# A change to a kernel

A Trainium2 kernel in raw Bass. Each change is traced through the code before it is run; then its result is given, and at the end why.

## The inputs

From the reference program:

~~~python
D_MODEL = 1024
BATCH = 1
SEQ = 256
DEPTH = 2
GRID_W = 64
CTX_LEN = 256
D_SSM = 512
SSM_GROUP = 16
N_SSM_GROUPS = D_SSM // SSM_GROUP
SSM_STATE = 64
D_CONV = 512
CONV_WIDTH = 31
CONV_PAD = CONV_WIDTH // 2
D_MIX = D_SSM + D_CONV
D_IN = D_SSM + 2 * D_CONV
D_FF = 2816
N_EXPERTS = 8
TOP_K = 2
D_FF_EXPERT = 2816
N_MOD = 6
EPS = 1e-6
DT_MIN = 1e-3
DT_MAX = 1e-1
kernel_name = "hybrid_s5_conformer_moe_dit"
~~~

The reference program's inputs, by name, type and shape:

~~~text
x: float32 [1, 256, 1024]
c: float32 [1, 1024]
ctx: float32 [1, 256, 1024]
c_ctx: float32 [1024]
w_ada: float32 [2, 1024, 6144]
b_ada: float32 [2, 6144]
g_pre_mix: float32 [2, 1024]
g_post_mix: float32 [2, 1024]
g_pre_ffn: float32 [2, 1024]
g_post_ffn: float32 [2, 1024]
w_in: float32 [2, 1024, 1536]
ssm_lam_re: float32 [2, 2, 32, 64]
ssm_lam_im: float32 [2, 2, 32, 64]
ssm_log_dt: float32 [2, 2, 32]
ssm_b_re: float32 [2, 2, 32, 64, 16]
ssm_b_im: float32 [2, 2, 32, 64, 16]
ssm_c_re: float32 [2, 2, 32, 16, 64]
ssm_c_im: float32 [2, 2, 32, 16, 64]
ssm_d: float32 [2, 512]
ssm_w_glu: float32 [2, 512, 512]
ssm_b_glu: float32 [2, 512]
conv_w: float32 [2, 31, 512]
conv_b: float32 [2, 512]
conv_ln_g: float32 [2, 512]
conv_ln_b: float32 [2, 512]
w_out: float32 [2, 1024, 1024]
ffn_w_gate: float32 [1, 1024, 2816]
ffn_w_up: float32 [1, 1024, 2816]
ffn_w_down: float32 [1, 2816, 1024]
moe_w_router: float32 [1, 1024, 8]
moe_b_router: float32 [1, 8]
moe_w_gate: float32 [1, 8, 1024, 2816]
moe_w_up: float32 [1, 8, 1024, 2816]
moe_w_down: float32 [1, 8, 2816, 1024]
~~~

## The kernel

This version passes the check below. Parts that the changes do not touch are left out, as marked.

~~~python
from contextlib import ExitStack
import concourse.bass as bass
from concourse import mybir
ALU = mybir.AluOpType
ACT = mybir.ActivationFunctionType
AX_X = mybir.AxisListType.X
F32 = mybir.dt.float32
I32 = mybir.dt.int32
U32 = mybir.dt.uint32
P = 128
HP = 64
TWO_PI = 6.283185307179586
# ... lines 13 to 18 left out
def hybrid_backbone(nc, x, c, ctx_in, c_ctx, w_ada, b_ada, g_pre_mix, g_post_mix, g_pre_ffn, g_post_ffn, w_in,
# ... lines 20 to 22 left out
    _, S, D = x.shape
    T = 2 * S
    L = w_ada.shape[0]
    KC = D // P
    DS = ssm_d.shape[1]
    MC = DS // P
    G, NS, GH = b_re.shape[2:]
# ... lines 30 to 34 left out
    CW = conv_w.shape[1]
    PAD = CW // 2
    FF = ffn_gate.shape[2]
    FN = FF // P
# ... lines 39 to 42 left out
    LAT = slice(S, T)
    ALL = slice(0, T)
    assert (S, D, L, DS, G, NS, GH, FN) == (256, 1024, 2, 512, 32, 64, 16, 22) and FE == FF
    with ExitStack() as stack:
        sems = {}
        def sem(name):
            if name not in sems:
                sems[name] = stack.enter_context(nc.semaphore(name))
            return sems[name]
# ... lines 52 to 54 left out
        aT = sb("aT", [P, KC, T])
# ... lines 56 to 60 left out
        ps = stack.enter_context(nc.psum_tensor("ps", [P, 8, 512], F32))
        def view(start, dims, names):
            size = 1
            for d in dims:
                size *= d
            return work[:, start:start + size].rearrange(f"p ({names}) -> p {names}", **dict(zip(names.split(), dims)))
# ... lines 67 to 75 left out
        T1 = view(14848, [G, 4, GH], "g i h")
        U = view(16896, [G, NJ], "g j")
        GO = view(16896, [MC, T], "m t")
# ... lines 79 to 92 left out
        hid = view(4608, [FN, T], "f t")
# ... lines 94 to 115 left out
        ones = sb("ones", [P, P])
        before = sb("before", [P, P])
        eyeh = sb("eyeh", [P, GH])
        eps_t = sb("eps_t", [P, 1])
        vT = sb("vT", [P, 112])
# ... lines 121 to 128 left out
        a1 = sb("a1", [P, 2, 64])
# ... lines 130 to 138 left out
        sq = sb("sq", [P, 2, T])
        std = sb("std", [P, T])
        rstd = sb("rstd", [P, T])
        sg = sb("sg", [P, 2, T])
# ... lines 143 to 191 left out
        def exchanged(l, m):
            return aT[:, MC + m, LAT if l else ALL].rearrange("p (i t) -> p i t", t=S)
        xin = aT[:, :, :].rearrange("p k t -> p (k t)").rearrange("p (i n) -> p i n", i=4)
        def slot(n):
# ... lines 196 to 201 stand in the diff
        def add_block(l, u, b):
            at["ada", l, u, b] = len(steps)
            steps.append([(0, 2, NU, w_ada[l, 2 * P * b:2 * P * b + 2 * P, NU * u:NU * u + NU]
                           .rearrange("(k p) n -> p k n", p=P))])
            used.append(("ada_done", BLOCKS * UNITS.index((l, u)) + b + 1))
# ... lines 207 to 212 left out
        for l in range(L):
            at["in", l] = len(steps)
            steps += [[cols(w_in[l], 512 * i, 512 * i + 512)] for i in range(3)]
            used += [(f"u_done{l}", 4), (f"vg_done{l}", MC), (f"vg_done{l}", MC)]
# ... lines 217 to 221 left out
            at["glu", l] = len(steps)
            steps += [[cols(w_glu[l], 0, DS)]]
            used += [(f"glu_done{l}", MC)]
            at["out", l] = len(steps)
            steps += [[cols(w_out[l], 512 * i, 512 * i + 512)] for i in range(2)]
# ... lines 227 to 236 stand in the diff
                add_unit(*UNITS[4])
        grouped = {at["glu", l]: w_glu[l] for l in range(L)}
        grouped.update({at["out", l] + i: w_out[l][:, 512 * i:512 * i + 512] for l in range(L) for i in range(2)})
        landed = []
        per_slot = [0, 0, 0]
        for n, s in enumerate(steps):
            per_slot[n % 3] += 16 * (len(s) if n not in grouped else MC + (grouped[n].shape[0] > DS))
            landed.append(per_slot[n % 3])
# ... lines 245 to 248 left out
        def weights(n, i=0):
            a, k, w, _ = steps[n][i]
            return slot(n)[:, a:a + k * w].rearrange("p (k w) -> p k w", k=k)
# ... lines 252 to 260 left out
        NC = len(CHUNK)
# ... lines 262 to 267 left out
        def width(i):
# ... lines 269 to 313 left out
        def _(sp):
            def load(n):
                if n >= 3:
                    name, count = used[n - 3]
                    sp.wait_ge(sem(name), count)
                if n in grouped:
                    src = by_group(grouped[n][0:DS], 0)
                    for k in range(MC):
                        sp.dma_start(weights(n)[:, k, :], src[k // 2, k % 2]).then_inc(sem(f"ring_in{n % 3}"), 16)
                    if grouped[n].shape[0] > DS:
                        sp.dma_start(weights(n)[:, MC:KC, :], grouped[n][DS:].rearrange("(k p) n -> p k n", p=P))\
                            .then_inc(sem(f"ring_in{n % 3}"), 16)
                    return
                for i, (_, _, _, src) in enumerate(steps[n]):
                    sp.dma_start(weights(n, i), src).then_inc(sem(f"ring_in{n % 3}"), 16)
# ... lines 329 to 335 left out
            sp.dma_start(rows_z[:, 2], lam_re.rearrange("l d (q a) p -> (l d q) (a p)", a=2)).then_inc(r, 16)
            sp.dma_start(rows_z[:, 3], lam_im.rearrange("l d (q a) p -> (l d q) (a p)", a=2)).then_inc(r, 16)
            sp.dma_start(load_dt, log_dt.rearrange("l d (q a) -> (l d q) a", a=2)).then_inc(r, 16)
            sp.dma_start(load_d, ssm_d.rearrange("l (g h) -> g l h", h=GH)).then_inc(r, 16)
            sp.dma_start(rows_v[96:96 + KC], c_ctx.rearrange("(c p) -> c p", p=P)).then_inc(r, 16)
            sp.dma_start(rows_v[96 + KC:96 + 2 * KC], c[0].rearrange("(c p) -> c p", p=P)).then_inc(r, 16)
            for i, src in enumerate((ctx_in, x)):
                sp.dma_start(xin[:, 2 * i:2 * i + 2, :], src[0].rearrange("(i p) n -> p i n", p=P)).then_inc(sem("x_in"), 16)
            def load_k(l, h, qq):
                n = 4 * l + 2 * h + qq
                R = R_of[qq]
                sp.wait_ge(sem("r_ready"), n + 1)
                if 2 * l + h:
                    sp.wait_ge(sem("y_chunks"), 2 * (2 * l + h))
# ... lines 350 to 356 left out
            k_after = {at["ada", 0, 1, 0]: [(0, 0, 0), (0, 0, 1)],
                       at["ada", 0, 2, 3]: [(0, 1, 0), (0, 1, 1)],
                       at["ada", 1, 2, 0]: [(1, 0, 0), (1, 0, 1)],
                       at["glu", 1]: [(1, 1, 0), (1, 1, 1)]}
            sp.wait_ge(sem("rows_in"), 16 * 13)
            sp.wait_ge(sem("more_rows_in"), 16 * 4)
            for n in range(len(steps)):
                load(n)
                if n == BLOCKS - 2:
                    sp.dma_start(early, w_ada[0, 2 * P * (BLOCKS - 1):2 * P * BLOCKS, 0:NU].rearrange("(k p) n -> p k n", p=P))\
                        .then_inc(sem("early_in"), 16)
                if n == at["in", 0]:
# ... lines 369 to 376 stand in the diff
                def load(n, i, src):
                    if n >= NBUF:
                        sp.wait_ge(sem("block_used"), n - NBUF + 1)
                    sp.dma_start(wblock(n)[:, :, 0:src.shape[2]], src.rearrange("e (k p) n -> p (e k) n", p=P))\
# ... lines 381 to 401 left out
            sp.wait_ge(sem("ftok_turned"), 4)
            sp.wait_ge(sem("ranked"), 1)
# ... lines 404 to 407 left out
            sp.wait_ge(sem("routed"), 1)
# ... lines 409 to 411 left out
            for i in range(2):
                sp.wait_ge(sem("rows_out"), i + 1)
                sp.dma_start(out[0, i * P:(i + 1) * P, :], hT[:, 4 * i:4 * i + 4, 0:S]).then_inc(sem("out_done"), 16)
            sp.wait_ge(sem("out_done"), 32)
        @block.gpsimd
        def _(pool):
# ... lines 418 to 424 left out
            pool.memset(ones[:], 1.0).then_inc(n, 1)
# ... lines 426 to 428 left out
            def load_c(l):
                for i, w in enumerate((c_re, c_im)):
# ... lines 431 to 437 left out
            pool.affine_select(out=before[:], in_=ones[:], compare_op=ALU.is_gt, fill=0.0, base=0,
                               pattern=[[1, P]], channel_multiplier=-1).then_inc(n, 1)
# ... lines 440 to 446 stand in the diff
                      allow_small_or_imprecise_dtypes=True).then_inc(sem("slots_counted"), 1)
            for k in range(KC):
# ... lines 449 to 451 left out
        def _(act):
# ... lines 453 to 468 left out
            act.activation(sc[:, :, 0:2].rearrange("p k s -> p s k"), vT[:, 96:112].rearrange("p (s k) -> p s k", s=2),
                           ACT.Silu).then_inc(sem("silu_c"), 1)
            for k in range(KC):
                act.wait_ge(sem("x_turned"), k + 1)
                act.activation(hT[:, k, :], ps[:, 3 + k % 4, :], ACT.Copy).then_inc(sem("x_copied"), 1)
# ... lines 474 to 477 left out
            def spread_in(l, h, qq, banks):
                n = quarter(l, h, qq)
                for i in range(4):
                    act.wait_ge(sem("w_turned"), 4 * n + i + 1)
                    act.activation(Wst[:, i // 2, i % 2, 4 * qq:4 * qq + 4, :],
                                   ps[:, banks[i], :].rearrange("p (q x) -> p q x", q=4), ACT.Copy).then_inc(sem("w_copied"), 1)
                for i in range(4):
                    d, r_ = i // 2, i % 2
                    b = Bb[:, r_, d, HQ * h + 4 * qq:HQ * h + 4 * qq + 4, :].rearrange("p q (s h) -> p q s h", s=1)
                    act.activation(table(h, qq, d)[:, r_].rearrange("p q (s h) -> p q s h", h=GH),
                                   b.broadcast_to([P, 4, CL, GH]), ACT.Copy).then_inc(sem("b_spread"), 1)
            def copy_u(l, i):
# ... lines 490 to 497 left out
                act.activation(dst[HP:P], src[:, 1], ACT.Copy).then_inc(sem(f"u_copied{l}"), 1)
# ... lines 499 to 505 left out
            def exchange(l, m):
                act.wait_ge(sem(f"gated{l}"), MC)
                for a in range(2):
                    to, fr = slice(HP * (1 - a), HP * (1 - a) + HP), slice(HP * a, HP * a + HP)
                    act.activation(exchanged(l, m)[to], apad[fr, m, l:2, PAD:PAD + S], ACT.Copy).then_inc(sem("exchanged"), 1)
            def sort_glu(l, k):
                n = at["glu", l]
                act.wait_ge(sem(f"ring_in{n % 3}"), landed[n])
# ... lines 514 to 526 left out
            def norm(n, src, ready):
                cs = norm_cols(n)
                for k in range(KC):
# ... lines 530 to 533 left out
                    act.activation(sq[:, i % 2, cs], src(k), ACT.Square, scale=D ** -0.5).then_inc(sem("sq_ready"), 1)
                root(n)
            def root(n):
                cs = norm_cols(n)
                act.wait_ge(sem("sq_used"), KC * n + KC)
                act.activation(std[:, cs], ps[:, 6, cs], ACT.Sqrt, bias=eps_t[:, 0:1]).then_inc(sem("std_ready"), 1)
            def shift(n):
                l, i = n // 4, 3 * (n % 4 // 2)
                for k in range(KC):
                    for j, (s, cols_) in enumerate(streams(norm_cols(n))):
                        act.wait_ge(sem(f"scaled{n}"), k * len(streams(norm_cols(n))) + j + 1)
                        act.activation(aT[:, k, cols_], aT[:, k, cols_], ACT.Identity,
                                       bias=modT[:, l, KC * i + k, s:s + 1]).then_inc(sem(f"a_ready{n}"), 1)
            def conv_out(l, m):
                act.wait_ge(sem("tap_used"), (l * MC + m + 1) * CW)
                n = T - S * l
                act.activation(aT[:, MC + m, S * l:T], ps[:, 7, 0:n], ACT.Identity,
                               bias=vT[:, 72 + MC * l + m:73 + MC * l + m])
                act.activation(apad[:, m, l:2, PAD:PAD + S], ps[:, 6, 0:n].rearrange("p (i t) -> p i t", t=S), ACT.Copy)\
                    .then_inc(sem(f"conv_copied{l}"), 1)
            root(0)
            for l in range(L):
                lat = LAT if l else ALL
                n0 = 4 * l
                if l:
                    norm(n0, lambda k: hT[:, k, norm_cols(n0)], lambda k: act.wait_ge(sem("h_ready3"), k + 1))
# ... lines 560 to 566 stand in the diff
                        o = X[:, i // 2, i % 2]
                        if i // 2:
                            o = o[:, ::-1]
                        act.activation(o, ps[:, i, :].rearrange("p (q i b) -> p i q b", i=NB, b=NB), ACT.Copy).then_inc(sem("x_states"), 1)
                def copy_r(h, qq, banks):
                    n = 4 * l + 2 * h + qq
                    for i in range(4):
                        act.wait_ge(sem("r_done"), 4 * n + 2 * (i // 2) + 2)
                        act.activation(R_of[qq][:, i // 2, i % 2], ps[:, banks[i], :].rearrange("p (q x) -> p q x", q=4),
                                       ACT.Copy).then_inc(sem("r_copied"), 1)
# ... lines 577 to 642 left out
                taps(l, 3, 8, CW - MC)
                last_taps(l)
                conv_out(l, 3)
# ... lines 646 to 677 stand in the diff
                act.activation(ftok[:, i // 2, 512 * (i % 2):512 * (i % 2) + 512], ps[:, i, :], ACT.Copy)\
                    .then_inc(sem("ftok_copied"), 1)
            act.wait_ge(sem("top2"), 1)
            act.activation(gw[:, :, 1:2], gw[:, :, 0:1], ACT.Exp).then_inc(sem("gate_exp"), 1)
            for i in range(4):
                act.wait_ge(sem("htok_turned"), i + 1)
                act.activation(htok[:, i // 2, 512 * (i % 2):512 * (i % 2) + 512], ps[:, i, :], ACT.Copy)\
                    .then_inc(sem("htok_copied"), 1)
            act.wait_ge(sem("gain_rows"), 1)
            act.activation(arow.rearrange("p (b n) -> p b n", b=2), ps[:, 6:8, :], ACT.Copy).then_inc(sem("arow_copied"), 1)
            def experts(ph):
# ... lines 689 to 694 left out
                for i in range(4):
                    act.wait_ge(sem("gates_turned"), 5 * ph + i + 1)
                    act.activation(Gt[:, 4 * (i // 2):4 * (i // 2) + 4, P * (i % 2):P * (i % 2) + P],
                                   ps[:, i, :].rearrange("p (r s) -> p r s", r=4), ACT.Copy).then_inc(sem("moved"), 1)
                act.wait_ge(sem("gates_turned"), 5 * ph + 5)
                act.activation(Gt[:, NE:NE + NW, :].rearrange("p r (t s) -> p t r s", t=2),
                               ps[:, 4, :].rearrange("p (t r s) -> p t r s", t=2, r=NW), ACT.Copy).then_inc(sem("moved"), 1)
                def copy_turned(i):
                    for j in range(parts(i)):
# ... lines 704 to 707 left out
                        act.activation(hTs[:, i % 2, t:t + nt, 0:rows],
                                       ps[:, 4, 0:P * nt].rearrange("p (t s) -> p t s", t=nt)[:, :, 0:rows],
                                       ACT.Copy).then_inc(sem("h_copied"), 1)
                def copy_y(p):
                    act.wait_ge(sem("block_used"), b0 + down_end[6 * p + 5])
                    if p0 + p:
                        act.wait_ge(sem("spread"), 4 * (p0 + p))
                    if p < NW:
                        last = act.activation(yH.rearrange("p (b n) -> p b n", b=2), ps[:, 5:7, :], ACT.Copy)
                    else:
                        act.activation(yH[:, 0:512], ps[:, 5, :], ACT.Copy)
                        for q in range(2):
                            last = act.activation(yB[TP * q:TP * q + TP, 256 * (q % 2):256 * (q % 2) + 256],
                                                  ps[TP * q:TP * q + TP, 6, 0:256], ACT.Copy)
                    last.then_inc(sem("y_ready"), 1)
# ... lines 723 to 745 left out
            act.activation(rms[:], ssq[:], ACT.Sqrt, bias=eps_t[:, 0:1]).then_inc(sem("rms_ready"), 1)
        @block.tensor
        def _(pe):
            def mm(o, lhs, rhs, start=True, stop=True):
                return pe.matmul(o, lhs, rhs, start=start, stop=stop)
            def turn(o, i, n=P):
                return pe.transpose(o, i, ident[0:n, 0:n])
            def step_in(n):
                pe.wait_ge(sem(f"ring_in{n % 3}"), landed[n])
# ... lines 755 to 776 left out
            def turn_c(l):
                pe.wait_ge(sem("c_in"), 16 * 32 * (l + 1))
                if l:
                    pe.wait_ge(sem("std_ready"), 3)
                for i in range(2):
                    for j in range(4):
                        last = turn(ps[:, 6 + i, P * j:P * j + P], Craw[:, i, j, :])
                    last.then_inc(sem("c_turned"), 1)
            def turn_in(l, h, qq, banks):
# ... lines 786 to 789 left out
                for i in range(4):
                    if banks[i] in banks[0:i]:
                        pe.wait_ge(sem("w_copied"), 4 * n + 1 + banks.index(banks[i]))
# ... lines 793 to 809 left out
            def norm(n, ks=range(KC)):
                cs = norm_cols(n)
                for k in ks:
                    pe.wait_ge(sem("sq_ready"), KC * n + k + 1)
                    mm(ps[:, 6, cs], ones[:], sq[:, (KC * n + k) % 2, cs], k == 0, k == KC - 1).then_inc(sem("sq_used"), 1)
# ... lines 815 to 834 left out
            pe.wait_ge(sem("mod"), 1)
# ... lines 836 to 838 left out
            def conv(l, m, k0=0, k1=CW):
# ... lines 840 to 845 left out
                for s in range(k0, k1):
                    k, i = ORDER[s], (l * MC + m) * CW + s
                    pe.wait_ge(sem("tap"), i + 1)
                    if k % 2 == 0:
                        for a in range(2):
                            last = mm(even[rows[a]], dgs[rows[a], i % 8, :], apad[rows[a], m, l:2, k:k + S], k == 0, k == CW - 1)
                    else:
# ... lines 853 to 855 left out
                        for a in range(2):
                            last = mm(odd[rows[1 - a], :, lo:hi], dgs[rows[a], i % 8, :],
                                      exchanged(l, m)[rows[a], :, lo + k - PAD:hi + k - PAD], k == PAD, k == CW - 2)
                    last.then_inc(sem("tap_used"), 1)
# ... lines 860 to 866 stand in the diff
                    if m >= 4:
                        pe.wait_ge(sem(f"y_copied{n}"), m - 3)
                    w = weights(w_at + m * P // width)
                    for k in range(nk):
                        if m == 0:
# ... lines 872 to 877 stand in the diff
                if l:
                    norm(n0)
                    for b in range(2, BLOCKS):
                        modulation(at["ada", 1, 1, b], b, 7)
                n_in = at["in", l]
                def project_u(i):
                    w = weights(n_in)
                    for k in range(KC):
                        if i == 0:
                            pe.wait_ge(sem(f"a_ready{n0}"), 2 * k + 2)
                        last = mm(ps[:, i, :], aT[:, k, i:T:4], w[:, k, :], k == 0, k == KC - 1)
# ... lines 889 to 895 stand in the diff
                        last = turn(ps[0:HP, i % 4, P * g:P * g + P], T1[:, 4 * i + g].rearrange("p i h -> p (i h)"))
                    last.then_inc(sem("u_turned"), 1)
                def project_vg(m, parts=(0, 1)):
                    for i in parts:
                        step_in(n_in + 1 + i)
                        if l == 0 and m >= 2:
                            pe.wait_ge(sem("gated0"), m - 1)
                        w = weights(n_in + 1 + i)
                        o = ps[:, 4 + m, S * i:S * i + S] if l else ps[:, 4 + i + 2 * (m % 2), :]
                        for k in range(KC):
                            last = mm(o, w[:, k, P * m:P * m + P], aT[:, k, lat], k == 0, k == KC - 1)
# ... lines 907 to 985 left out
                else:
                    project_u(0)
                    project_u(1)
                    pe.wait_ge(sem("mod"), 5)
# ... lines 990 to 1008 left out
                for m in range(MC):
                    last = mm(ps[:, 7, lat], ones[:], aT[:, MC + m, lat], m == 0, m == MC - 1)
# ... lines 1011 to 1015 left out
                for m in range(MC):
                    for k in range(MC):
                        last = mm(ps[:, m, lat], w[:, k, P * m:P * m + P], aT[:, k, lat], k == 0, k == MC - 1)
                    last.then_inc(sem(f"glu_done{l}"), 1)
# ... lines 1020 to 1029 stand in the diff
                        modulation(at["ada", 1, 0, b], b, 7)
                norm(n0 + 2)
# ... lines 1032 to 1056 stand in the diff
            pe.wait_ge(sem("router_in"), 32)
            for tt in range(2):
                tok = slice(S + P * tt, S + P * tt + P)
                for k in range(KC):
                    if tt == 0:
                        pe.wait_ge(sem("a_ready6"), k + 1)
                    mm(ps[:, 4, NE * tt:NE * tt + NE], aT[:, k, tok], wr[:, k, :], k == 0, False)
                last = mm(ps[:, 4, NE * tt:NE * tt + NE], ones[0:1, :], br[:], False, True)
            last.then_inc(sem("logits"), 1)
            for i in range(4):
                for k in range(4):
                    last = turn(ps[:, i, P * k:P * k + P], aT[:, 4 * (i % 2) + k, S + P * (i // 2):S + P * (i // 2) + P])
# ... lines 1069 to 1079 left out
            mm(ps[:, 5, 2 * NE:3 * NE], ones[:], mask[:, 1], False, True).then_inc(sem("counted"), 1)
# ... lines 1081 to 1085 left out
            def experts(ph):
# ... lines 1087 to 1123 left out
                def project_in(n, i, bank, between):
                    r, w = items[i][0], width(i)
                    for d in range(KC // 2):
                        pe.wait_ge(sem(f"block_in{n % NBUF}"), 16 * (n // NBUF + 1))
                        b = wblock(n)
                        for j in range(2):
                            k = 2 * d + j
                            if heavy(i):
                                lhs = xg[:, k, P * r:P * r + P]
                                mm(ps[:, bank, :], lhs, b[:, j, 0:512], k == 0, k == KC - 1)
                                last = mm(ps[:, bank + 1, 0:w - 512], lhs, b[:, j, 512:w], k == 0, k == KC - 1)
                            else:
                                lhs = xg[:, k, SLOT0[r]:SLOT0[r] + HP]
# ... lines 1137 to 1139 left out
                                if big(i):
                                    lhs = xg[:, k, SLOT0[r] + HP:SLOT0[r + 1]]
# ... lines 1142 to 1148 left out
                def project_out(n, i):
# ... lines 1150 to 1153 left out
                    for d in range(w // 256):
                        pe.wait_ge(sem(f"block_in{n % NBUF}"), 16 * (n // NBUF + 1))
                        b = wblock(n)
                        for j in range(2):
                            t = 2 * d + j
                            first, end = c == 0 and t == 0, c == NC - 1 and t == w // P - 1
# ... lines 1160 to 1173 left out
                def spread(p, q, bank):
# ... lines 1175 to 1181 left out
                    if p < NW:
                        mm(o, Gt[:, p, tok], yH[:, 512 * g:512 * g + 512], True, False)
                        mm(o, Gt[half, NH + p, tok], yL[half, :], False, True).then_inc(sem("spread"), 1)
# ... lines 1185 to 1187 left out
                    mm(o, Gt[half, NH + p, tok], yL[half, :], False, True).then_inc(sem("spread"), 1)
# ... lines 1189 to 1218 left out
        def _(dve):
# ... lines 1220 to 1247 left out
            dve.tensor_copy(vT[:], ps[:, 0, 0:112]).then_inc(sem("par"), 1)
            dve.tensor_copy(bT[:], ps[:, 0, 128:128 + L * NM]).then_inc(sem("par"), 1)
            for l in range(L):
                for b, k in ((1, 0), (2, 1)):
                    src = ps[:, b, 256 * (b - 1):256 * (b - 1) + MC * L * CW].rearrange("p (m k) -> p m k", m=MC)
                    taken = slice(l * CW + k, (l + 1) * CW, 2)
                    dve.tensor_copy(cwT[:, :, taken], src[:, :, taken]).then_inc(sem("par"), 1)
# ... lines 1255 to 1267 left out
            for k in range(KC):
# ... lines 1269 to 1271 left out
                stt(sq[:, k % 2, :], hT[:, k, :], 1.0 / D, hT[:, k, :], ALU.mult, ALU.mult).then_inc(sem("sq_ready"), 1)
# ... lines 1273 to 1372 left out
            def modulate(l, u, bank, rows):
# ... lines 1374 to 1377 left out
                tt_(modT[:, l, m0:m0 + 2 * KC, :], rows.rearrange("p (m s) -> p m s", s=32)[:, :, 0:2],
                    bT[:, NM * l + m0:NM * l + m0 + 2 * KC].rearrange("p (m s) -> p m s", s=1).broadcast_to([P, 2 * KC, 2]),
                    ALU.add).then_inc(sem("mod"), 1)
                dve.wait_ge(sem("mod"), n + 1)
# ... lines 1382 to 1438 left out
            def norm(n):
                cs = norm_cols(n)
# ... lines 1441 to 1449 left out
            def add_back(n, y):
                norm(n)
                ss = streams(norm_cols(n))
                for k in range(KC):
                    for s, cs in ss:
                        stt(y(k, cs), y(k, cs), amp[:, n // 4, n % 4, k, s:s + 1], rstd[:, cs], ALU.mult, ALU.mult)\
                            .then_inc(sem(f"y_scaled{n}"), 1)
                    if k:
                        dve.wait_ge(sem(f"y_scaled{n}"), len(ss) * k)
                        cs = norm_cols(n)
                        tt_(hT[:, k - 1, cs], hT[:, k - 1, cs], y(k - 1, cs), ALU.add).then_inc(sem(f"h_ready{n}"), 1)
# ... lines 1461 to 1470 stand in the diff
                    v = table[:].rearrange("p r (l d q) -> p r l d q", l=L, d=2)[:, r, l, :, qs]
                    return v.rearrange("p d (q b) -> p d q b", b=1)
# ... lines 1473 to 1475 left out
                mark(dve.tensor_copy(kre, coef(a1, 0).broadcast_to(shape)))
# ... lines 1477 to 1519 left out
                for d in range(2):
                    for r in range(2):
                        for i in range(2):
                            g = gpre[:, d, r if i == 0 else 1 - r].rearrange("p q (i b) -> p q i b", i=1).broadcast_to(shape)
                            k = aw[:, i, l, d, qs].rearrange("p q (i b) -> p q i b", b=1).broadcast_to(shape)
                            made = mark(tt_(prods[2 * r + i], g, k, ALU.mult))
# ... lines 1526 to 1538 left out
            for l in range(L):
                lat = LAT if l else ALL
# ... lines 1541 to 1580 left out
                recur(l, 1, within=lambda: toeplitz(l, 1, 0), after=lambda: toeplitz(l, 1, 1))
# ... lines 1582 to 1585 left out
                conv_sum(2)
                modulate(l, 2, ADA_BANK[l, 2], rowsT)
                conv_sum(3)
# ... lines 1589 to 1621 stand in the diff
            dve.memset(hT[:, :, 0:S], 0.0).then_inc(sem("spread_zeroed"), 1)
            dve.wait_ge(sem("logits"), 1)
            link(dve.tensor_copy(lg[:], ps[:, 4, 0:2 * NE].rearrange("p (i e) -> p i e", i=2)))
# ... lines 1625 to 1634 left out
            tt_(gw[:, :, 0:1], top[:, :, 1:2], top[:, :, 0:1], ALU.subtract).then_inc(sem("top2"), 1)
# ... lines 1636 to 1700 left out
            def experts(ph):
                b0, i0, p0 = ph * n_blocks, ph * NI, ph * NH
                def copy_y(p):
                    dve.wait_ge(sem("block_used"), b0 + down_end[6 * p + 5])
                    if p0 + p:
                        dve.wait_ge(sem("spread"), 4 * (p0 + p))
                    if p >= NW:
                        for q in range(2, 4):
                            dve.tensor_copy(yB[TP * q:TP * q + TP, 256 * (q % 2):256 * (q % 2) + 256],
                                            ps[TP * q:TP * q + TP, 6, 0:256])
                    dve.tensor_copy(yL, ps[:, 7, :]).then_inc(sem("y_ready"), 1)
# ... lines 1712 to 1758 left out
def kernel(**inputs):
# ... lines 1760 to 1765 left out
    for name in _INS:
        a = _np.ascontiguousarray(inputs[name])
        arrays[f"in_{name}_dram"] = a
        args.append(nc.dram_tensor(f"in_{name}_dram", a.shape, _mybir.dt.from_np(a.dtype), kind="ExternalInput").ap())
    for i, (shape, dtype) in enumerate(_OUTS):
        dt = _mybir.dt.from_np(_np.dtype(dtype))
        args.append(nc.dram_tensor(f"out_{i}_dram", shape, dt, kind="ExternalOutput").ap())
# ... lines 1773 to 1776 left out
~~~

## The check

Each version is built for the chip and then run in the instruction-level simulator with its race detector on. The run must end, and the outputs must be finite and agree with the reference within bounds. A version can fail by a data race, a semaphore race, a deadlock, NaN or inf, wrong values, a read of memory that it has not written, or a refusal by the build. The simulator fills memory that was never written with NaN and refuses most reads of bytes that still belong to an earlier tile.

## Change 1, to the kernel above

~~~diff
--- before.py
+++ after.py
@@ -196,6 +196,21 @@
             return ring[:, (n % 3) * SLOT:(n % 3 + 1) * SLOT]
         def cols(w, a, b, at=0):
             return at, w.shape[0] // P, b - a, w[:, a:b].rearrange("(k p) n -> p k n", p=P)
+        FU = FN // 2
+        FH = KC // 2
+        Sums = view(0, [2, 4, FH, P], "j s k m")
+        Tsum = view(15872, [3, FH, 2, P], "n k i t")
+        by_half = lambda v: v.rearrange("p (i h t) -> p i h t", i=2, h=2)
+        B_of = aT[:].rearrange("p k (i h t) -> p k i h t", i=2, h=2)
+        def T_of(n):
+            return B_of[:, 0:FH, :, 1, :] if n == 3 else Tsum[:, {1: 0, 2: 1, 4: 2}[n]]
+        PRODUCTS = (1, 5, 2, 6, 3, 7, 4)
+        def product(n):
+            return ps[:, PRODUCTS.index(n), 0:256].rearrange("p (i t) -> p i t", i=2)
+        def carried(b, n):
+            return sq[:, b % 2, 256 * n:256 * n + 256].rearrange("p (i t) -> p i t", i=2)
+        def made(b, n):
+            return 7 * b + PRODUCTS.index(n) + 1
         NU = 2 * D
         BLOCKS = 4
         steps, used, at = [], [], {}
@@ -227,10 +242,11 @@
             used += [(f"y_done{4 * l + 1}", 4 * i + 4) for i in range(2)]
             if l == 0:
                 add_unit(*UNITS[3])
-                for i in range(FN // 2):
+                for i in range(FU):
                     at["ffn", i] = len(steps)
-                    steps.append([cols(ffn_gate[0], 256 * i, 256 * i + 256), cols(ffn_up[0], 256 * i, 256 * i + 256, 2048)])
-                    used.append(("ffn_done", 2 * i + 2))
+                    steps.append([cols(w, FF // 2 * h + P * i, FF // 2 * h + P * i + P, 2048 * j + 1024 * h)
+                                  for j, w in enumerate((ffn_gate[0], ffn_up[0])) for h in range(2)])
+                    used.append(("ffn_p", 14 * i + 14))
                 at["down"] = len(steps)
                 steps += [[cols(ffn_down[0], P * i, P * i + P)] for i in range(KC)]
                 used += [("y_done3", i + 1) for i in range(KC)]
@@ -369,8 +385,8 @@
                     load_b(0)
                 for part in k_after.get(n, ()):
                     load_k(*part)
-                if n == at["ffn", 3]:
-                    sp.wait_ge(sem("y_done1"), KC)
+                if n == at["down"] + 2:
+                    sp.wait_ge(sem("ffn_p"), 14 * FU)
                     load_b(1)
             def experts(ph, expert):
                 n = ph * n_blocks
@@ -440,7 +456,7 @@
             pool.wait_ge(n, 6)
             pool.wait_ge(sem("mod"), 1)
             load_c(0)
-            pool.wait_ge(sem("y_done1"), KC)
+            pool.wait_ge(sem("ffn_p"), 14 * FU)
             load_c(1)
             pool.wait_ge(sem("h_ready5"), KC)
             pool.iota(iota_s, pattern=[[1, NSLOTS]], base=0, channel_multiplier=0,
@@ -560,7 +576,7 @@
                 shift(n0)
                 def copy_t1(i):
                     act.wait_ge(sem(f"u_done{l}"), i + 1)
-                    act.activation(T1[:, :, i, :], ps[:, i, :].rearrange("p (g h) -> p g h", h=GH), ACT.Copy).then_inc(sem(f"t1_copied{l}"), 1)
+                    act.activation(T1[:, :, i, :], ps[:, i, :].rearrange("p (g h) -> p g h", h=GH), ACT.Copy).then_inc(sem("t1_copied"), 1)
                 def copy_x(h):
                     for i in range(4):
                         act.wait_ge(sem("x_done"), 4 * (2 * l + h) + i + 1)
@@ -646,32 +662,37 @@
                 copy_yt(1)
                 gelu(1)
                 for m in range(MC):
-                    act.wait_ge(sem(f"centred{l}"), m + 1)
+                    act.wait_ge(sem("centred"), MC * l + m + 1)
                     if m >= 2:
-                        act.wait_ge(sem(f"ln_used{l}"), m - 1)
+                        act.wait_ge(sem("ln_used"), MC * l + m - 1)
                     act.activation(sq[:, m % 2, lat], aT[:, MC + m, lat], ACT.Square, scale=DS ** -0.5).then_inc(sem("ln_sq"), 1)
-                act.wait_ge(sem(f"ln_used{l}"), MC)
+                act.wait_ge(sem("ln_used"), MC * l + MC)
                 act.activation(std[:, lat], ps[:, 6, lat], ACT.Sqrt, bias=eps_t[:, 0:1]).then_inc(sem("ln_std"), 1)
                 for m in range(MC):
                     act.wait_ge(sem(f"glu_done{l}"), m + 1)
                     if m >= 2:
-                        act.wait_ge(sem(f"glu_used{l}"), m - 1)
+                        act.wait_ge(sem("glu_used"), MC * l + m - 1)
                     act.activation(sg[:, m % 2, lat], ps[:, m, lat], ACT.Sigmoid,
-                                   bias=vT[:, 64 + MC * l + m:65 + MC * l + m]).then_inc(sem(f"glu_sig{l}"), 1)
+                                   bias=vT[:, 64 + MC * l + m:65 + MC * l + m]).then_inc(sem("glu_sig"), 1)
                 for m in range(MC):
-                    act.wait_ge(sem(f"ln_scaled{l}"), m + 1)
+                    act.wait_ge(sem("ln_scaled"), MC * l + m + 1)
                     act.activation(aT[:, MC + m, lat], aT[:, MC + m, lat], ACT.Silu,
                                    scale=vT[:, 80 + MC * l + m:81 + MC * l + m],
-                                   bias=vT[:, 88 + MC * l + m:89 + MC * l + m]).then_inc(sem(f"cv_ready{l}"), 1)
+                                   bias=vT[:, 88 + MC * l + m:89 + MC * l + m]).then_inc(sem("cv_ready"), 1)
                 norm(n0 + 1, lambda k: yE[:, k, lat], lambda k: act.wait_ge(sem(f"y_copied{n0 + 1}"), k + 1))
                 norm(n0 + 2, lambda k: hT[:, k, lat], lambda k: act.wait_ge(sem(f"h_ready{n0 + 1}"), k + 1))
                 shift(n0 + 2)
                 if l == 0:
-                    for i in range(FN):
-                        act.wait_ge(sem("ffn_done"), i + 1)
-                        if i >= 2:
-                            act.wait_ge(sem("hid_ready"), i - 1)
-                        act.activation(sg[:, i % 2, :], ps[:, 2 * (i % 3), :], ACT.Silu).then_inc(sem("ffn_silu"), 1)
+                    for b in range(2 * FU):
+                        if b >= 2:
+                            act.wait_ge(sem("ffn_c"), 7 * b - 7)
+                        for i, n in enumerate((1, 5)):
+                            act.wait_ge(sem("ffn_p"), made(b, n))
+                            act.activation(carried(b, i), product(n), ACT.Copy).then_inc(sem("ffn_t"), 1)
+                        if b % 2 == 0:
+                            for i, n in enumerate((4, 7)):
+                                act.wait_ge(sem("ffn_c"), 7 * b + n)
+                                act.activation(sg[:, i, :], sg[:, i, :], ACT.Silu).then_inc(sem("ffn_silu"), 1)
                     norm(3, lambda k: aT[:, k, :], lambda k: act.wait_ge(sem("y_copied3"), k + 1))
             for i in range(4):
                 act.wait_ge(sem("ftok_turned"), i + 1)
@@ -860,7 +881,35 @@
                     if s in placed.get((l, m), ()):
                         layer, u, b = placed[l, m][s]
                         modulation(at["ada", layer, u, b], b, ADA_BANK[layer, u])
-            def project(n, w_at, width, rhs, ready, nk, cs):
+            def strassen_in():
+                def make(b, n, lhs, rhs):
+                    if b == 0 and n >= 4:
+                        pe.wait_ge(sem("ffn_tokens"), {5: 1, 6: 2, 7: 3, 4: 4}[n])
+                    if b:
+                        taken = {2: 1, 6: 2, 3: 3, 7: 5, 4: 7}
+                        pe.wait_ge(*(sem("ffn_c"), 7 * b - 7 + taken[n]) if n in taken else
+                                   (sem("ffn_t"), 2 * b - 2 + (1, 5).index(n) + 1))
+                    for k in range(FH):
+                        if b == 0 and n <= 2:
+                            pe.wait_ge(sem("a_ready2"), 2 * (k if n == 1 else FH + k) + 2)
+                        last = mm(product(n), lhs(k), rhs(k), k == 0, k == FH - 1)
+                    last.then_inc(sem("ffn_p"), 1)
+                for b in range(2 * FU):
+                    i, j = b // 2, b % 2
+                    if j == 0:
+                        step_in(at["ffn", i])
+                    a1, a2 = weights(at["ffn", i], 2 * j), weights(at["ffn", i], 2 * j + 1)
+                    s1, s2, s3, s4 = [Sums[:, j, n] for n in range(4)]
+                    make(b, 1, lambda k: a1[:, k, :], lambda k: B_of[:, k, :, 0, :])
+                    pe.wait_ge(sem("ffn_s"), 4 * b + 1)
+                    make(b, 5, lambda k: s1[:, k, :], lambda k: T_of(1)[:, k])
+                    make(b, 2, lambda k: a1[:, FH + k, :], lambda k: B_of[:, FH + k, :, 0, :])
+                    pe.wait_ge(sem("ffn_s"), 4 * b + 4)
+                    make(b, 6, lambda k: s2[:, k, :], lambda k: T_of(2)[:, k])
+                    make(b, 3, lambda k: s4[:, k, :], lambda k: B_of[:, FH + k, :, 1, :])
+                    make(b, 7, lambda k: s3[:, k, :], lambda k: T_of(3)[:, k])
+                    make(b, 4, lambda k: a2[:, FH + k, :], lambda k: T_of(4)[:, k])
+            def project(n, w_at, width, rhs, ready, nk, cs, between=None):
                 for m in range(KC):
                     if m * P % width == 0:
                         step_in(w_at + m * P // width)
@@ -872,6 +921,8 @@
                             ready(k)
                         last = mm(ps[:, m % 4, cs], w[:, k, m * P % width:m * P % width + P], rhs(k), k == 0, k == nk - 1)
                     last.then_inc(sem(f"y_done{n}"), 1)
+                    if between and m == 2:
+                        between()
             for l in range(L):
                 lat = LAT if l else ALL
                 n0 = 4 * l
@@ -889,7 +940,7 @@
                     last.then_inc(sem(f"u_done{l}"), 1)
                 def turn_u(i):
                     if i < 4:
-                        pe.wait_ge(sem(f"t1_copied{l}"), 4)
+                        pe.wait_ge(sem("t1_copied"), 4 * l + 4)
                     else:
                         pe.wait_ge(sem(f"u_copied{l}"), i - 3)
                     for g in range(4):
@@ -1020,10 +1071,10 @@
                     if m == 1:
                         for j in range(MC):
                             pe.wait_ge(sem("ln_sq"), MC * l + j + 1)
-                            mm(ps[:, 6, lat], ones[:], sq[:, j % 2, lat], j == 0, j == MC - 1).then_inc(sem(f"ln_used{l}"), 1)
+                            mm(ps[:, 6, lat], ones[:], sq[:, j % 2, lat], j == 0, j == MC - 1).then_inc(sem("ln_used"), 1)
                 pe.wait_ge(sem("go_ready"), l + 1)
                 project(n0 + 1, at["out", l], 512, lambda k: GO[:, k, lat] if k < MC else aT[:, k, lat],
-                        lambda k: pe.wait_ge(sem(f"cv_ready{l}"), k - MC + 1) if k >= MC else None, KC, lat)
+                        lambda k: pe.wait_ge(sem("cv_ready"), MC * l + k - MC + 1) if k >= MC else None, KC, lat)
                 norm(n0 + 1)
                 if l == 0:
                     for b in range(2):
@@ -1032,25 +1083,12 @@
                 if l == 0:
                     for b in range(2, BLOCKS):
                         modulation(at["ada", 1, 0, b], b, 7)
-                    for i in range(FN):
-                        n = at["ffn", i // 2]
-                        if i % 2 == 0:
-                            step_in(n)
-                        if i >= 3:
-                            pe.wait_ge(sem("hid_ready"), i - 2)
-                        for j in range(2):
-                            w = weights(n, j)
-                            for k in range(KC):
-                                if i == 0 and j == 0:
-                                    pe.wait_ge(sem("a_ready2"), 2 * k + 2)
-                                last = mm(ps[:, 2 * (i % 3) + j, :], w[:, k, P * (i % 2):P * (i % 2) + P], aT[:, k, :],
-                                          k == 0, k == KC - 1)
-                        last.then_inc(sem("ffn_done"), 1)
-                        if i == 12:
-                            pe.wait_ge(sem("mod"), 4)
-                            turn_c(1)
+                    strassen_in()
+                    def tables():
+                        pe.wait_ge(sem("mod"), 4)
+                        turn_c(1)
                     pe.wait_ge(sem("hid_ready"), FN)
-                    project(3, at["down"], P, lambda k: hid[:, k, :], lambda k: None, FN, ALL)
+                    project(3, at["down"], P, lambda k: hid[:, k, :], lambda k: None, FN, ALL, tables)
                     norm(3)
                     for b in range(2):
                         modulation(at["ada", 1, 1, b], b, 7)
@@ -1461,10 +1499,12 @@
                 dve.wait_ge(sem(f"y_scaled{n}"), len(ss) * KC)
                 cs = norm_cols(n)
                 tt_(hT[:, KC - 1, cs], hT[:, KC - 1, cs], y(KC - 1, cs), ALU.add).then_inc(sem(f"h_ready{n}"), 1)
-            def copy_y(n, y):
+            def copy_y(n, y, between=None):
                 for m in range(KC):
                     dve.wait_ge(sem(f"y_done{n}"), m + 1)
                     dve.tensor_copy(y(m, norm_cols(n)), ps[:, m % 4, norm_cols(n)]).then_inc(sem(f"y_copied{n}"), 1)
+                    if between:
+                        between(m)
             def recur(l, h, within=None, after=None):
                 qs = slice(HQ * h, HQ * h + HQ)
                 def coef(table, r):
@@ -1589,33 +1629,87 @@
                 dve.wait_ge(sem("ln_sum"), l + 1)
                 link(ts_(rstd[:, lat], ps[:, 7, lat], 1.0 / DS, None, ALU.mult))
                 for m in range(MC):
-                    tt_(aT[:, MC + m, lat], aT[:, MC + m, lat], rstd[:, lat], ALU.subtract).then_inc(sem(f"centred{l}"), 1)
+                    tt_(aT[:, MC + m, lat], aT[:, MC + m, lat], rstd[:, lat], ALU.subtract).then_inc(sem("centred"), 1)
                 dve.wait_ge(sem("ln_std"), l + 1)
-                dve.wait_ge(sem(f"centred{l}"), MC)
+                dve.wait_ge(sem("centred"), MC * l + MC)
                 link(dve.reciprocal(rstd[:, lat], std[:, lat]))
                 for m in range(MC):
-                    tt_(aT[:, MC + m, lat], aT[:, MC + m, lat], rstd[:, lat], ALU.mult).then_inc(sem(f"ln_scaled{l}"), 1)
+                    tt_(aT[:, MC + m, lat], aT[:, MC + m, lat], rstd[:, lat], ALU.mult).then_inc(sem("ln_scaled"), 1)
                 for m in range(MC):
-                    dve.wait_ge(sem(f"glu_sig{l}"), m + 1)
-                    tt_(GO[:, m, lat], aT[:, m, lat], sg[:, m % 2, lat], ALU.mult).then_inc(sem(f"glu_used{l}"), 1)
-                dve.wait_ge(sem(f"glu_used{l}"), MC)
+                    dve.wait_ge(sem("glu_sig"), MC * l + m + 1)
+                    tt_(GO[:, m, lat], aT[:, m, lat], sg[:, m % 2, lat], ALU.mult).then_inc(sem("glu_used"), 1)
+                dve.wait_ge(sem("glu_used"), MC * l + MC)
                 ts_(tick[:], eps_t[:], 0.0, None, ALU.mult).then_inc(sem("go_ready"), 1)
                 copy_y(n0 + 1, lambda k, cs: yE[:, k, cs])
                 add_back(n0 + 1, lambda k, cs: yE[:, k, cs])
                 dve.wait_ge(sem(f"h_ready{n0 + 1}"), KC)
                 scale(n0 + 2)
                 if l == 0:
-                    for i in range(FN):
-                        dve.wait_ge(sem("ffn_silu"), i + 1)
-                        tt_(hid[:, i, :], sg[:, i % 2, :], ps[:, 2 * (i % 3) + 1, :], ALU.mult).then_inc(sem("hid_ready"), 1)
-                        if i == 2:
+                    def weight_sums(b):
+                        n, j = at["ffn", b // 2], b % 2
+                        if j == 0:
+                            dve.wait_ge(sem(f"ring_in{n % 3}"), landed[n])
+                        if b >= 2:
+                            dve.wait_ge(sem("ffn_p"), made(b - 2, 7))
+                        a11, a12 = [weights(n, 2 * j)[:, FH * h:FH * h + FH, :] for h in range(2)]
+                        a21, a22 = [weights(n, 2 * j + 1)[:, FH * h:FH * h + FH, :] for h in range(2)]
+                        o = [Sums[:, j, i] for i in range(4)]
+                        tt_(o[0], a21, a22, ALU.add).then_inc(sem("ffn_s"), 1)
+                        tt_(o[2], a11, a21, ALU.subtract).then_inc(sem("ffn_s"), 1)
+                        dve.wait_ge(sem("ffn_s"), 4 * b + 1)
+                        tt_(o[1], o[0], a11, ALU.subtract).then_inc(sem("ffn_s"), 1)
+                        dve.wait_ge(sem("ffn_s"), 4 * b + 3)
+                        tt_(o[3], a12, o[1], ALU.subtract).then_inc(sem("ffn_s"), 1)
+                    def combine(b, out, a, of, after=0, product_of=None):
+                        if product_of:
+                            dve.wait_ge(sem("ffn_p"), made(b, product_of))
+                        if after:
+                            dve.wait_ge(sem("ffn_c"), 7 * b + after)
+                        tt_(out, a, of, ALU.add).then_inc(sem("ffn_c"), 1)
+                    weight_sums(0)
+                    dve.wait_ge(sem("a_ready2"), 2 * KC)
+                    first, second = [[B_of[:, FH * j:FH * j + FH, :, h, :] for h in range(2)] for j in range(2)]
+                    tt_(T_of(1), first[1], first[0], ALU.subtract).then_inc(sem("ffn_tokens"), 1)
+                    dve.wait_ge(sem("ffn_tokens"), 1)
+                    tt_(T_of(2), second[1], T_of(1), ALU.subtract).then_inc(sem("ffn_tokens"), 1)
+                    tt_(T_of(3), second[1], first[1], ALU.subtract).then_inc(sem("ffn_tokens"), 1)
+                    dve.wait_ge(sem("ffn_tokens"), 2)
+                    tt_(T_of(4), second[0], T_of(2), ALU.subtract).then_inc(sem("ffn_tokens"), 1)
+                    for b in range(2 * FU):
+                        i, j = b // 2, b % 2
+                        if b + 1 < 2 * FU:
+                            weight_sums(b + 1)
+                        if b == 4:
                             modulate(1, 0, 7, rowsT)
-                        if i == 14:
+                        if i and j == 0:
+                            dve.wait_ge(sem("hid_ready"), 2 * i)
+                        first, second = (hid[:, i, :], hid[:, FU + i, :]) if j else (sg[:, 0, :], sg[:, 1, :])
+                        c11, c12 = [by_half(first)[:, :, h] for h in range(2)]
+                        c21, c22 = [by_half(second)[:, :, h] for h in range(2)]
+                        sum1, p5 = carried(b, 0), carried(b, 1)
+                        dve.wait_ge(sem("ffn_t"), 2 * b + 2)
+                        combine(b, c11, product(2), sum1, product_of=2)
+                        combine(b, sum1, product(6), sum1, after=1, product_of=6)
+                        combine(b, c12, product(3), p5, product_of=3)
+                        combine(b, c12, c12, sum1, after=3)
+                        combine(b, sum1, product(7), sum1, after=4, product_of=7)
+                        if j:
+                            dve.wait_ge(sem("ffn_silu"), 2 * i + 1)
+                            tt_(first, first, sg[:, 0, :], ALU.mult).then_inc(sem("hid_ready"), 1)
+                        combine(b, c22, p5, sum1, after=5)
+                        combine(b, c21, product(4), sum1, product_of=4)
+                        if j:
+                            dve.wait_ge(sem("ffn_silu"), 2 * i + 2)
+                            dve.wait_ge(sem("ffn_c"), 7 * b + 7)
+                            tt_(second, second, sg[:, 1, :], ALU.mult).then_inc(sem("hid_ready"), 1)
+                    dve.wait_ge(sem("hid_ready"), FN)
+                    def tables(m):
+                        if m == 2:
                             load_b(1)
                             load_c(1)
-                        if i == 16:
+                        if m == 3:
                             out_table(1, 0)
-                    copy_y(3, lambda k, cs: aT[:, k, cs])
+                    copy_y(3, lambda k, cs: aT[:, k, cs], tables)
                     add_back(3, lambda k, cs: aT[:, k, cs])
                     dve.wait_ge(sem("h_ready3"), KC)
             dve.memset(yB, 0.0).then_inc(sem("spread_zeroed"), 1)
~~~

### Trace

1. Inventory, in diff order.
   - Helpers: `Sums` is work columns 0–4096 (2·4·4·128). `Tsum` is 15872–18944 (3·4·2·128). `T_of(3)` lies inside `aT`. `product(n)` uses PSUM banks 0–6, and `carried` is halves of `sq`.
   - Ring steps: each `ffn` step has four pieces and is released by `ffn_p`.
   - SP: `load_b(1)` moves to `at["down"] + 2`, behind `ffn_p`.
   - Pool: `load_c(1)` waits on `ffn_p`.
   - ACT: `t1_copied`, `centred`, `ln_used`, `glu_used`, `glu_sig`, `ln_scaled` and `cv_ready` lose their layer suffix; there is a new copy/Silu loop.
   - PE: `strassen_in`, `project(..., between)`, `turn_c(1)` moved into the down projection, and the renames.
   - DVE: `copy_y(..., between)`, renames, `weight_sums`, `combine`, and table building moved.

2. Is the algebra right? `weights(n, 2*j)` is the first FF half and `2*j+1` the second; K halves split at FH=4. So a11, a12, a21, a22 are blocks of the transposed weight. `first` is [B11, B12] and `second` is [B21, B22].
   - Sums: s1=a21+a22, s3=a11−a21, s2=s1−a11, s4=a12−s2.
   - Tokens: T1=B12−B11, T2=B22−T1, T3=B22−B12, T4=B21−T2.
   - Products: P1=a11·B11, P5=s1·T1, P2=a12·B21, P6=s2·T2, P3=s4·B22, P7=s3·T3, P4=a22·T4.
   - Combines: c11=P1+P2; sum1=P1+P6; c12=P3+P5+sum1; sum1+=P7; c22=P5+sum1; c21=sum1+P4. T4 has the opposite sign to the usual form, so adding P4 is correct.
   - These are Winograd's identities, all in F32.

3. Do the output rows land in the right `hid` slots? FF/2 = 1408 = 11·128. Step i covers rows 128i and 1408+128i, stored in `hid[:, i]` and `hid[:, FU + i]`. The down projection reads `hid[:, k, :]` for k=0..21, in FF order. Tokens split as `(i h t)` with 2·2·128, and `by_half` undoes the same split. They land correctly.

4. Ring accounting. The pieces sit at 2048j+1024h, each 8·128=1024 wide, ending at 4096, the same extent as before. `landed` grows 16·4 per step through `len(s)`. Release is `ffn_p` 14i+14: i=0 gives 14, i=10 gives 154 = 7·22. DVE also reads the slot; is that covered? PE waits `ffn_s` 4b+4 before P6, so every DVE sum precedes the last product. Covered.

5. `Sums` reuse. `weight_sums(b)` for b≥2 waits `made(b - 2, 7)` = 7(b−2)+6; for b=2 that is 6. In issue order 1,5,2,6,3,7,4, P7 is sixth, and s1, s2, s4, s3 are all used by then. The Trainium skill (TensorE: matmul) states that MATMULs start and end in program order. Within one call, `ffn_s` 4b+1 guards o[1]'s read of o[0], and 4b+3 guards o[3]'s read of o[1].

6. Can this cycle? On DVE, trip b runs `weight_sums(b+1)` before combining b. It needs P7 of b−1, which the combines of b−1 already consumed. Ring step i+1 needs only the release of step i−2. The last trip, b=21, skips the call. No cycle.

7. PSUM reuse. For b=1: P1 waits `ffn_t` 1, P5 waits 2, P2 waits `ffn_c` 1, P6 2, P3 3, P7 5, P4 7. The `ffn_c` numbering is c11=1, sum1=2, c12=3, c12=4, sum1=5, c22=6, c21=7, so each threshold is the reader of that bank. At b=21 the base is 140, also right. Each bank has one reader engine at a time, ordered after `ffn_p`. Before b=0, `a_ready2` follows ACT's root and the DVE `y_copied1` reads, so banks 0–6 are drained.

8. `carried` slots. ACT at b≥2 waits `ffn_c` 7b−7, the end of b−2: for b=2 it is 7. DVE waits `ffn_t` 2b+2 before reading. The in-place sum1 writes wait `after=1` and `after=4`. The previous `sq` user is norm(2); root(2) waits `sq_used` 24 before ACT reaches the loop. norm(3) starts after `y_copied3`, behind all combines.

9. The `sg` path. Gate at b=0: Silu on half 0 waits `ffn_c` 4 (c11 and c12 done), on half 1 waits 7. At b=1, DVE waits `ffn_silu` 1 and multiplies `first`; its c11 and c12 are complete since the sum1 step waited `after=4`. `second` waits 7b+7. At b=2, `hid_ready` 2 precedes new `sg` writes. Total `hid_ready` is 2·11 = 22 = FN.

10. Token sums. T3 overwrites B12 in place; T1's read of B12 is complete by `ffn_tokens` 1. Does any product need B12? P1, P2 and P3 read B11, B21 and B22, so no. DVE waits `a_ready2` 16, so ACT's shift is finished. PE waits 1,2,3,4 for P5, P6, P7, P4. `Tsum` overlaps `GO` (16896–18944), whose PE reads ended before `y_done1`, which precedes `a_ready2`. `hid` occupies 4608–15872, disjoint from `Sums` and `Tsum`.

11. Moved tables. SP and Pool wait `ffn_p` 154, after the last read of `Sums` and `Tsum`; whether the loaded buffers overlap those columns no longer matters. `modulate(1, 0, 7, rowsT)` still runs inside the loop; where `rowsT` lies is left out, so nothing is inferred. PE runs `turn_c(1)` after m=2; banks 6 and 7 are free, since `hid_ready` 22 covers the P4 read and `mod` 4 covers bank 7. DVE does `load_c(1)` after copying m=2. Could norm(3) overwrite bank 6 too early? m=7 of the projection waits `y_copied3` 4, posted by the DVE copy for m=3, behind `load_c(1)` on its strict FIFO.

12. Does SP block the projection? At down+2 it loads first, then waits `ffn_p` 154, already attainable, then continues to down+3. DVE waiting in `load_c(1)` needs PE only for `turn_c`, already issued after m=2.

13. Renamed semaphores. Per layer there are 4 increments each. The l=1 waits become 4l+4, MC·l+m+1, MC·l+m−1, MC·l+MC and MC·l+k−MC+1; for k=7, l=1 that is 8. Each name has one incrementing engine, in order, so earlier-layer counts cannot meet later thresholds. All printed uses are converted.

14. Operand legality. Matmul rhs [P,2,128] matches the output, 256 fp32 in one bank. Each combine has at most one PSUM input, within the limit the Trainium skill (PSUM) gives for VectorE. The token sums have three free dimensions, and rows k and i are evenly spaced. `made` at the old `mark(...)` line is assigned inside a nested function, so the helper is shadowed only there.

15. Forecast. No fault emerges. The riskiest new access is T3 written over B12 in `aT`; `dve.wait_ge(sem("a_ready2"), 2 * KC)` and the `ffn_tokens` waits close it. Residual risk sits in left-out buffer placements such as `rowsT`. The change should pass.

Verdict before the run: it passes the check (chance of passing: 83 in 100).

### Result

The version passed the check. It also gave the right result on a Trainium2 chip.

## Why change 1 passed

A near version failed with a data race:

~~~text
PsumBankConflict: PSUM bank conflict (core 0): PE WRITE(ps) and the earlier Activation READ(ps) both use PSUM bank 0, partitions 0-31, and nothing orders them: the earlier instruction is Activation instruction #323 and engine PE is only synchronized with Activation instructions through #322.
Prior Instruction I-3765 : ACT Activation wait:S[ffn_p]>=1 out=[dt.float32@sq_set:[[1024, 128], [1, 256]]] in=[dt.float32@ps_set:[[4096, 128], [1, 256]], 0, 1, 0] func=ActivationFunctionType.Copy  update:S[ffn_t]++1
[cut]
~~~

From that version to this one (the hunks that bear on the fault; 2 others are left out):

~~~diff
--- before.py
+++ after.py
@@ -206,6 +206,6 @@
             return B_of[:, 0:FH, :, 1, :] if n == 3 else Tsum[:, {1: 0, 2: 1, 4: 2}[n]]
         PRODUCTS = (1, 5, 2, 6, 3, 7, 4)
-        def product(b, n):
-            return ps[:, PRODUCTS.index(n), 256 * (b % 2):256 * (b % 2) + 256].rearrange("p (i t) -> p i t", i=2)
+        def product(n):
+            return ps[:, PRODUCTS.index(n), 0:256].rearrange("p (i t) -> p i t", i=2)
         def carried(b, n):
             return sq[:, b % 2, 256 * n:256 * n + 256].rearrange("p (i t) -> p i t", i=2)
@@ -886,8 +886,12 @@
                     if b == 0 and n >= 4:
                         pe.wait_ge(sem("ffn_tokens"), {5: 1, 6: 2, 7: 3, 4: 4}[n])
+                    if b:
+                        taken = {2: 1, 6: 2, 3: 3, 7: 5, 4: 7}
+                        pe.wait_ge(*(sem("ffn_c"), 7 * b - 7 + taken[n]) if n in taken else
+                                   (sem("ffn_t"), 2 * b - 2 + (1, 5).index(n) + 1))
                     for k in range(FH):
                         if b == 0 and n <= 2:
                             pe.wait_ge(sem("a_ready2"), 2 * (k if n == 1 else FH + k) + 2)
-                        last = mm(product(b, n), lhs(k), rhs(k), k == 0, k == FH - 1)
+                        last = mm(product(n), lhs(k), rhs(k), k == 0, k == FH - 1)
                     last.then_inc(sem("ffn_p"), 1)
                 for b in range(2 * FU):
@@ -895,6 +899,4 @@
                     if j == 0:
                         step_in(at["ffn", i])
-                    if b >= 2:
-                        pe.wait_ge(sem("ffn_c"), 7 * b - 7)
                     a1, a2 = weights(at["ffn", i], 2 * j), weights(at["ffn", i], 2 * j + 1)
                     s1, s2, s3, s4 = [Sums[:, j, n] for n in range(4)]
~~~

The place most easily broken is the reuse of PSUM banks 0–6 from one block `b` to the next. `product(n)` gives each product one bank, always columns 0:256, and every trip writes the same seven banks. ACT reads the banks of products 1 and 5, and DVE reads the other five. The lines that keep this right are `taken = {2: 1, 6: 2, 3: 3, 7: 5, 4: 7}` and the wait on `ffn_c` at `7 * b - 7 + taken[n]`, or on `ffn_t` at `2 * b - 2 + (1, 5).index(n) + 1`. For b=1, P1 waits `ffn_t` 1 and P4 waits `ffn_c` 7, so each bank's one reader is done before PE writes.

The near version alternated column halves, `256 * (b % 2)`, and waited only from `b >= 2`, for block b−2. Both halves lie in one 2 KiB bank. Its message names PE writing bank 0 while an ACT copy that waits `S[ffn_p]>=1` and updates `ffn_t` reads it: product 1 of block 0, likely against P1 of block 1. The rule, in the message and the Trainium skill's PSUM page, is that order must hold by bank and quadrant, not by column.

The trace in hindsight. The forecast was right. Step 7 decided it, with the threshold for each of the seven banks correctly matched to that bank's reader. Its base for b=21, 140, recounts as 7·21−7. Step 11's "nothing is inferred" about `rowsT` rested on left-out lines, and step 15 kept that doubt; the pass settles it, as far as the simulator and one chip run show.

To carry over. When products of successive blocks share PSUM banks, check for each bank that the next TensorE write waits on the engine that reads the bank; alternating column halves of one bank does not replace that wait.
